# A change to a kernel

A Trainium2 kernel in Tile. Each change is traced through the code before it is run; then its result is given, and at the end why.

## The inputs

From the reference program:

~~~python
D_MODEL = 1024
BATCH = 1
SEQ = 1024
DEPTH = 1
DEC_BATCH = 8
DEC_SEQ = 1
PAST_LEN = 8192
PAGE_SIZE = 128
S5_WIDTH = D_MODEL // 2
S5_GROUP = 16
S5_GROUPS = S5_WIDTH // S5_GROUP
S5_STATE = 64
DT_MIN = 1e-3
DT_MAX = 1e-1
RWKV_HEAD = 64
RWKV_WIDTH = D_MODEL // 2
RWKV_HEADS = RWKV_WIDTH // RWKV_HEAD
W_LORA = 64
A_LORA = 64
G_LORA = 128
N_SHIFT = 3 * RWKV_WIDTH + W_LORA + A_LORA + G_LORA
RWKV_SPLITS = (RWKV_WIDTH, 2 * RWKV_WIDTH, 3 * RWKV_WIDTH, 3 * RWKV_WIDTH + W_LORA, 3 * RWKV_WIDTH + W_LORA + A_LORA)
N_IN = S5_WIDTH + N_SHIFT + 2 * D_MODEL
D_FF = 128 * ((8 * D_MODEL // 3 + 127) // 128)
N_MOD = 9
NORM_EPS = 1e-6
GN_EPS = 64e-5
kernel_name = 'hybrid_s5_rwkv7_macaron_adaln_step'
_first_inputs = setup_inputs
_narrow_inputs = setup_inputs
~~~

The reference program's inputs, by name, type and shape:

~~~text
x_prompt: float32 [1, 1024, 1024]
x_sample: float32 [8, 1, 1024]
c_prompt: float32 [1, 1024]
c_sample: float32 [8, 1024]
state_s5_re: float32 [8, 32, 64]
state_s5_im: float32 [8, 32, 64]
state_wkv: float32 [8, 8, 64, 64]
state_shift: float32 [8, 1792]
w_ada: float32 [1024, 9216]
b_ada: float32 [9216]
g_ffn1: float32 [1024]
g_mix: float32 [1024]
g_ffn2: float32 [1024]
g_final: float32 [1024]
ffn1_w1: float32 [1024, 2816]
ffn1_w3: float32 [1024, 2816]
ffn1_w2: float32 [2816, 1024]
ffn2_w1: float32 [1024, 2816]
ffn2_w3: float32 [1024, 2816]
ffn2_w2: float32 [2816, 1024]
w_in: float32 [1024, 4352]
mu_shift: float32 [1792]
s5_lam_re: float32 [32, 64]
s5_lam_im: float32 [32, 64]
s5_log_dt: float32 [32]
s5_b_re: float32 [32, 64, 16]
s5_b_im: float32 [32, 64, 16]
s5_c_re: float32 [32, 16, 64]
s5_c_im: float32 [32, 16, 64]
s5_d: float32 [512]
s5_glu_v: float32 [512, 1024]
s5_glu_g: float32 [512, 1024]
rwkv_w0: float32 [512]
rwkv_w2: float32 [64, 512]
rwkv_a0: float32 [512]
rwkv_a2: float32 [64, 512]
rwkv_g2: float32 [128, 512]
rwkv_k_k: float32 [512]
rwkv_k_a: float32 [512]
rwkv_r_k: float32 [8, 64]
rwkv_ln_w: float32 [512]
rwkv_ln_b: float32 [512]
rwkv_proj: float32 [512, 1024]
w_out: float32 [1024, 1024]
~~~

## The kernel

This version passes the check below. Parts that the changes do not touch are left out, as marked.

~~~python
import math
from contextlib import ExitStack
from itertools import chain, cycle
import numpy as np
import concourse.bacc as bacc
import concourse.bass as bass
import concourse.tile as tile
from concourse import mybir
from concourse.bass_utils import run_bass_kernel_spmd
F32 = mybir.dt.float32
F32R = mybir.dt.float32r
I32 = mybir.dt.int32
U32 = mybir.dt.uint32
AF = mybir.ActivationFunctionType
ALU = mybir.AluOpType
AX = mybir.AxisListType
PSUM = bass.MemoryType.PSUM
DRAM = bass.MemoryType.DRAM
P = 128
D = 1024
KD = D // P
NP = 1024
NB = 8
T = NP + NB
CH = T // 3
LP = NP - 2 * CH
FF = 2816
NF = FF // P
NORM_EPS = 1e-6
GN_EPS = 64e-5
HS = (slice(0, 64), slice(64, 128))
CF = (("ident", P), ("ones", P), ("bones", P), ("su", 64), ("ui", 64), ("up", P), ("i64", 64))
CF_W = sum(w for _, w in CF)
# ... lines 34 to 50 left out
def cs(c):
    return slice(c * CH, (c + 1) * CH)
class Net:
    def __init__(self, tc, ins, outs, ctx):
        self.tc = tc
        self.nc = tc.nc
        self.i = ins
        self.o = outs
        self.io = {**ins, **outs}
        self.ctx = ctx
        self.n = 0
        self.gates = {}
        self.a = {}
    def nm(self, s):
        self.n += 1
        return f"{s}_{self.n}"
    def pool(self, ctx, name, bufs=1, space=None, side=None):
        kw = dict(name=name, bufs=bufs)
        if space is not None:
            kw["space"] = space
        if space is not DRAM:
            kw["reuse_waits"] = "tile"
        if side is not None:
            kw["side"] = side
        return ctx.enter_context(self.tc.tile_pool(**kw))
    def t(self, pool, shape, tag, dt=F32, bufs=None):
        kw = {} if bufs is None else {"bufs": bufs}
        return pool.tile(list(shape), dt, name=self.nm(tag), tag=tag, **kw)
# ... lines 79 to 97 left out
    def split(self, hi, lo, src):
        nc = self.nc
        nc.scalar.copy(hi, src)
        nc.vector.tensor_sub(lo, src, hi.bitcast(F32))
    def wload(self, *srcs, pool=None):
        nc = self.nc
        wp, nw, rp, nr = pool or (self.wp if isinstance(self.wp, tuple) else next(self.wp))
        shape = [P] + list(srcs[0].shape[1:])
        n = shape[1]
        if len(srcs) > 1:
            shape[1] *= len(srcs)
        raw = self.t(rp or self.wp[0], shape, "wr", bufs=nr)
        hi = self.t(wp, shape, "wh", F32R, bufs=nw)
        lo = self.t(wp, shape, "wl", F32R, bufs=nw)
        for q, src in enumerate(srcs):
            nc.sync.dma_start(raw if len(srcs) == 1 else raw[:, q * n:(q + 1) * n], src)
        self.split(hi, lo, raw)
        return hi, lo
    def wcols(self, w, j, n=P, pool=None):
        return self.wload(w[:, j * n:(j + 1) * n].rearrange("(k p) f -> p k f", p=P), pool=pool)
    def dense(self, terms, c, cols=None, pt=None, ends=(True, True)):
        nc = self.nc
        cols = cs(c) if cols is None else cols
        n = cols.stop - cols.start
        pt = self.t(self.pp, [P, n], next(self.banks)) if pt is None else pt
        last = len(terms) - 1 if ends[1] else -1
        for q, (wh, wl, xh, xl) in enumerate(terms):
            nc.tensor.matmul(pt, wh, xh[:, cols], start=q == 0 and ends[0], stop=False)
            nc.tensor.matmul(pt, wh, xl[:, cols], start=False, stop=False)
            nc.tensor.matmul(pt, wl, xh[:, cols], start=False, stop=q == last)
        return pt
    def dense_first(self, ws, xh, xl, c, mid=None):
        nc = self.nc
        pts = [self.t(self.pp, [P, CH], next(self.banks)) for _ in ws]
        cols, last = cs(c), KD - 1
        for k in range(KD):
            if mid is not None and k == KD // 2:
                mid()
            for pt, (wh, wl) in zip(pts, ws):
                nc.tensor.matmul(pt, wh[:, k], xh[k][:, cols], start=k == 0, stop=False)
                nc.tensor.matmul(pt, wh[:, k], xl[k][:, cols], start=False, stop=False)
                nc.tensor.matmul(pt, wl[:, k], xh[k][:, cols], start=False, stop=k == last)
        return pts
    def tr(self, out, in_):
        k = in_.shape[0]
        self.nc.tensor.transpose(out, in_, self.ident[:k, :k])
    def ada_init(self, sp):
        nc, cp = self.nc, self.cp
        c9 = self.t(sp, [P, D], "xin", bufs=3)[0:9]
        nc.scalar.dma_start(c9[0:1, :], self.i["c_prompt"])
        nc.scalar.dma_start(c9[1:9, :], self.i["c_sample"])
        nc.scalar.activation(c9, c9, AF.Silu)
        ba = self.t(sp, [72, P], "ba")
        nc.scalar.dma_start(ba, self.i["b_ada"].rearrange("(m p) -> m p", p=P))
        gn = self.t(sp, [32, P], "gn")
        for q, g in enumerate(("g_ffn1", "g_mix", "g_ffn2", "g_final")):
            nc.scalar.dma_start(gn[8 * q:8 * q + 8, :], self.i[g].rearrange("(m p) -> m p", p=P))
        cT = self.t(cp, [P, KD, 32], "cT")
        nc.vector.memset(cT, 0.0)
        pt = self.t(self.pp, [P, KD, 9], "mm")
        for k in range(KD):
            self.tr(pt[:, k, :], c9[:, k * P:(k + 1) * P])
        nc.vector.tensor_copy(cT[:, :, 0:9], pt)
        self.cT = cT
        pt = self.t(self.pp, [P, 104], "mm")
        self.tr(pt[:, 0:72], ba)
        self.tr(pt[:, 72:104], gn)
        vb = self.t(cp, [P, 104], "vb")
        nc.vector.tensor_copy(vb, pt)
        self.bada = vb[:, 0:72]
        self.gn = vb[:, 72:104]
        self.mod = self.t(cp, [P, 72, 9], "mod")
    def ada_steps(self, strips, pool):
        nc = self.nc
        w = self.i["w_ada"]
        ng = len(strips)
        pt = self.t(self.pp, [P, 512], "ada")
        for k in range(KD):
            for g, c0 in enumerate(strips):
                wt = self.t(pool, [P, 512], "wada")
                nc.sync.dma_start(wt, w[k * P:(k + 1) * P, c0:c0 + 512])
                nc.tensor.matmul(pt[32 * g:32 * g + 32, :], self.cT[:, k, :], wt, start=k == 0, stop=k == KD - 1)
            if k < KD - 1:
                yield
        m = 32 * ng
        row = self.t(pool, [P, 512], "adarow", bufs=1)
        nc.vector.tensor_copy(row[:m], pt[:m])
        pq = self.t(self.pp, [P, 4, P], "ada")
        for q in range(4):
            self.tr(pq[:, q, :m], row[:m, q * P:(q + 1) * P])
        for g, c0 in enumerate(strips):
            m0 = c0 // P
            nc.vector.tensor_add(
                self.mod[:, m0:m0 + 4, :], pq[:, :, 32 * g:32 * g + 9],
                self.bada[:, m0:m0 + 4].unsqueeze(2).to_broadcast([P, 4, 9]))
        yield
    def norm_params(self, q, ks):
        nc = self.nc
        a = self.a[q]
        n = ks.stop - ks.start
        sc = self.mod[:, 24 * q + 8 + ks.start:24 * q + 8 + ks.stop, :]
        nc.vector.scalar_tensor_tensor(
            a[:, ks, :], sc, 1.0, self.gn[:, 8 * q + ks.start:8 * q + ks.stop].unsqueeze(2).to_broadcast([P, n, 9]),
            op0=ALU.add, op1=ALU.mult)
    def gate_params(self, q, mul):
        nc = self.nc
        if q not in self.gates:
            g = self.gates[q] = self.t(self.cp, [P, 8, 9], f"modG{q}")
            nc.vector.tensor_scalar(g, self.mod[:, 24 * q + 16:24 * q + 24, :], mul, None, op0=ALU.mult)
        return self.gates[q]
    def rsqrt(self, pt, scale, eps_col, pool, floor=None, n=CH, m=P, tmp=None, nv=1):
        nc = self.nc
        sfx = "" if n == CH else str(n)
        v = self.t(pool, [P, n], "rs_v" + sfx, bufs=3 if n == 1 else nv)[:m]
        y, a = (self.t(pool, [P, n], tmp or tag + sfx, bufs=1 if tmp is None and n > 1 else 3)[:m] for tag in ("rs_y", "rs_a"))
        if floor is None:
            e = self.eps[:m, eps_col:eps_col + 1]
            nc.vector.tensor_scalar(v, pt, scale, e, op0=ALU.mult, op1=ALU.add)
        else:
            nc.vector.tensor_scalar(v, pt, floor, None, op0=ALU.max)
        self.root(v, y, a)
        return v
    def root(self, v, y, a):
        nc = self.nc
        nc.scalar.activation(y, v, AF.Abs_reciprocal_sqrt)
        nc.vector.tensor_mul(a, y, y)
        nc.vector.scalar_tensor_tensor(a, a, -0.5, v, op0=ALU.mult, op1=ALU.mult)
        nc.vector.scalar_tensor_tensor(v, a, 1.5, y, op0=ALU.add, op1=ALU.mult)
    def square_chunk(self, h, c, pool):
        nc = self.nc
        acc = [None, None]
        for k in range(KD):
            sq = self.t(pool, [P, CH], "ss_sq" if k > 1 else f"ss_{k}", bufs=3 if k > 1 else 1)
            nc.scalar.activation(sq, h[k][:, cs(c)], AF.Square)
            if k < 2:
                acc[k] = sq
            else:
                nc.vector.tensor_add(acc[k % 2], acc[k % 2], sq)
        return acc
    def rstd_chunk(self, acc, pool, tag="mm", nv=1):
        nc = self.nc
        pt = self.t(self.pp, [P, CH], tag)
        for z in range(2):
            nc.tensor.matmul(pt, self.ones, acc[z], start=z == 0, stop=z == 1)
        return self.rsqrt(pt, 1.0 / D, 0, pool, tmp="ss_sq", nv=nv)
    def norm_apply(self, h, q, c, rs, xh, xl, pool, nt):
        nc, v = self.nc, self.nc.vector
        sh, a = self.mod[:, 24 * q:24 * q + 8, :], self.a[q]
        n = LP if c == 2 else CH
        ts = {}
        if c == 2:
            smp = self.t(pool, [P, KD, NB], "nm_s", bufs=1)
            for k in range(KD):
                nc.gpsimd.tensor_mul(smp[:, k], h[k][:, NP:], rs[:, n:])
            nc.gpsimd.tensor_mul(smp, smp, a[:, :, 1:9])
            nc.gpsimd.tensor_add(smp, smp, sh[:, :, 1:9])
        for k in range(KD + 1):
            if k < KD:
                t = ts[k] = self.t(pool, [P, CH], "nm_t", bufs=nt)
                x = h[k][:, cs(c)]
                v.scalar_tensor_tensor(t[:, :n], x[:, :n], a[:, k, 0:1], rs[:, :n], op0=ALU.mult, op1=ALU.mult)
                nc.scalar.activation(xh[k][:, cs(c)][:, :n], t[:, :n], AF.Identity, bias=sh[:, k, 0:1])
            if k:
                k, t = k - 1, ts.pop(k - 1)
                hi, lo = xh[k][:, cs(c)], xl[k][:, cs(c)]
                v.scalar_tensor_tensor(lo[:, :n], t[:, :n], sh[:, k, 0:1], hi[:, :n].bitcast(F32),
                                       op0=ALU.add, op1=ALU.subtract)
                if c == 2:
                    self.split(hi[:, n:], lo[:, n:], smp[:, k])
    def norm_steps(self, h, q, pool, params=True, nt=2, nv=1):
        self.a[q] = self.t(self.cp, [P, 8, 9], f"modA{q}")
        if params:
            self.norm_params(q, slice(0, 8))
        rs, sq = {}, {}
        def square(c):
            sq[c] = self.square_chunk(h, c, pool)
        def scale(c, tag):
            rs[c] = self.rstd_chunk(sq.pop(c), pool, tag, nv)
        return square, scale, lambda c, xh, xl: self.norm_apply(h, q, c, rs.pop(c), xh, xl, pool, nt)
    def resid(self, h, hin, pt, g, d, c):
        nc = self.nc
        np_ = LP if c == 2 else CH
        c0 = c * CH
        nc.vector.scalar_tensor_tensor(
            h[d][:, c0:c0 + np_], pt[:, :np_], g[:, d, 0:1], hin[d][:, c0:c0 + np_],
            op0=ALU.mult, op1=ALU.add)
        if c == 2:
            tm = self.t(self.cp, [P, NB], "resid_s", bufs=4)
            nc.vector.tensor_mul(tm, pt[:, LP:], g[:, d, 1:9])
            nc.vector.tensor_add(h[d][:, NP:], tm, hin[d][:, NP:])
    def ffn(self, h, q, w1, w3, w2, xh, xl, gp, groups, hooks=None, wp2=None, wide=None, wp1=None, ng=3):
        nc = self.nc
        def hidden(a1, a3, gh, gl, c, pts=None):
            p1, p3 = pts or [
                self.dense([(a[0][:, k], a[1][:, k], xh[k], xl[k]) for k in range(KD)], c) for a in (a1, a3)]
            s = self.t(gp, [P, CH], "silu", bufs=2)
            nc.scalar.activation(s, p1, AF.Silu)
            nc.vector.tensor_mul(s, s, p3)
            self.split(gh[:, cs(c)], gl[:, cs(c)], s)
            if hooks is not None:
                next(hooks, None)
        def out(b, gt, c, mid=None):
            g = self.gate_params(q, 0.5)
            for d in range(KD):
                if d == KD // 2 and mid is not None:
                    mid()
                ds_ = slice(d * P, (d + 1) * P)
                p2 = self.dense([(b[e][0][:, ds_], b[e][1][:, ds_], *gt[e]) for e in range(len(gt))], c)
                self.resid(h, h, p2, g, d, c)
        tiles = lambda: [self.t(gp, [P, T], tg, F32R, bufs=ng) for tg in ("gh", "gl")]
        load2 = lambda fs: [self.wload(w2[f * P:(f + 1) * P, :], pool=wp2) for f in fs]
        for fs in groups:
            aw, gt, b = {}, {}, None
            for step in wide or ("H.0", "H.1", "O0", "O1", "O2"):
                mid = None
                if isinstance(step, tuple):
                    step, mid = step
                if callable(step):
                    step()
                elif step[0] == "O":
                    b = b or load2(fs)
                    out(b, [gt[e] for e in range(len(fs))], int(step[1]), mid)
                else:
                    cc, e = step[1:].split(".")
                    if e == "+":
                        for e in (0, 1):
                            if e not in aw:
                                aw[e] = self.wcols(w1, fs[e]), self.wcols(w3, fs[e])
                                gt[e] = tiles()
                        pts = self.dense_first([*aw[0], *aw[1]], xh, xl, int(cc), mid)
                        for e in (0, 1):
                            hidden(*aw[e], *gt[e], int(cc), pts[2 * e:2 * e + 2])
                        continue
                    for e in (range(len(fs)) if e == "*" else (int(e),)):
                        if e not in aw:
                            aw[e] = self.wcols(w1, fs[e]), self.wcols(w3, fs[e], pool=wp1 if e else None)
                            gt[e] = tiles()
                        for c in (range(3) if cc == "" else (int(cc),)):
                            hidden(*aw[e], *gt[e], c)
    def load_x(self, h, g, pool):
        nc = self.nc
        xt = []
        n = 3 if g < 2 else 2
        for j in range(n):
            x = self.t(pool, [P, D], "xin", bufs=3)
            r0 = (3 * g + j) * P
            nc.sync.dma_start(x, self.i["x_prompt"][0, r0:r0 + P, :])
            xt.append(x)
        m = n * P
        if g == 2:
            xs = self.t(pool, [NB, D], "xin", bufs=3)
            nc.sync.dma_start(xs, self.i["x_sample"].rearrange("b s d -> (b s) d"))
            xt.append(xs)
            m += NB
        for k in range(KD):
            pt = self.t(self.pp, [P, 3 * P], "mm")
            for j, x in enumerate(xt):
                self.tr(pt[:, j * P:j * P + x.shape[0]], x[:, k * P:(k + 1) * P])
            dst = h[k][:, 3 * g * P:3 * g * P + m]
            if k % 2:
                nc.vector.tensor_copy(dst, pt[:, :m])
            else:
                nc.scalar.copy(dst, pt[:, :m])
    def final_out(self, h, c, pool, gf):
        nc, v = self.nc, self.nc.vector
        for t0 in range(c * CH, (c + 1) * CH, P):
            n = min(P, (c + 1) * CH - t0)
            m = min(n, NP - t0)
            ss = self.t(pool, [P, 2], "f_ss", bufs=3)[:n]
            pts = []
            for half in range(2):
                pt = self.t(self.pp, [P, 4, P], "mm")[:n]
                for j in range(4):
                    self.tr(pt[:, j, :], h[half * 4 + j][:, t0:t0 + n])
                pts.append(pt.rearrange("p j t -> p (j t)"))
                sq = self.t(pool, [P, 512], "f_sq", bufs=1)[:n]
                nc.scalar.activation(sq, pts[-1], AF.Square, accum_out=ss[:, half:half + 1])
            v.tensor_add(ss[:, 0:1], ss[:, 0:1], ss[:, 1:2])
            rs = self.rsqrt(ss[:, 0:1], 1.0 / D, 0, pool, n=1, m=n)
            for half in range(2):
                fs = slice(512 * half, 512 * half + 512)
                y = self.t(pool, [P, 512], "yout", bufs=4)[:n]
                if half:
                    nc.scalar.activation(y, pts[half], AF.Copy, scale=rs)
                    nc.gpsimd.tensor_mul(y, y, gf[:n, fs])
                else:
                    v.scalar_tensor_tensor(y, pts[half], rs, gf[:n, fs], op0=ALU.mult, op1=ALU.mult)
                nc.sync.dma_start(self.o["y_prompt"][0, t0:t0 + m, fs], y[:m])
                if m < n:
                    nc.sync.dma_start(self.o["y_sample"].rearrange("b s d -> (b s) d")[:, fs], y[m:])
    def exp_small(self, out, x, pool, n):
        nc = self.nc
# ... lines 390 to 428 left out
    def cmul(self, ore, oim, are, aim, bre, bim, t1, eng=None):
        e = eng or self.nc.vector
        e.tensor_mul(ore, are, bre)
        e.tensor_mul(t1, aim, bim)
        e.tensor_sub(ore, ore, t1)
        e.tensor_mul(oim, are, bim)
        e.tensor_mul(t1, aim, bre)
        e.tensor_add(oim, oim, t1)
    def s5_prep(self, sp):
# ... lines 438 to 503 left out
        bsrc = self.t(sp, [P, 2, 16, 16], "bsrc")
        for z, nm in enumerate(("s5_b_re", "s5_b_im")):
            nc.sync.dma_start(bsrc[:, z], i[nm].rearrange("(gp g2) n c -> (g2 n) gp c", g2=2))
        bb = self.t(sp, [P, 2, 16, 16], "bb")
        tb = self.t(sp, [P, 16, 16], "tb")
        bc = lambda a: a.unsqueeze(2).to_broadcast([P, 16, 16])
        self.cmul(bb[:, 0], bb[:, 1], bc(kre), bc(kim), bsrc[:, 0], bsrc[:, 1], tb)
        cT = self.t(sp, [P, 2, 16, 16], "cTs")
        for z, nm in enumerate(("s5_c_re", "s5_c_im")):
            src = i[nm].rearrange("g c n -> (g c) n")
            for qd in range(4):
                craw = self.t(sp, [P, 64], "craw", bufs=2)
# ... lines 516 to 524 left out
        for g in range(16):
# ... lines 526 to 545 left out
            for g2 in range(2):
                pk = self.t(self.pp, [16, P], "ada")
                rows = slice(64 * g2, 64 * g2 + 64)
                for z in range(2):
                    nc.tensor.matmul(pk, bb[rows, z, g, :],
# ... lines 551 to 565 left out
    def s5_quarter(self, qd, X, Xs, us, Z, h0, zs, dbc, pool, tag):
        nc, v = self.nc, self.nc.vector
        gs = slice(4 * qd, 4 * qd + 4)
        bp = self.t(pool, [P, 4, 2, P], "q_bp")
        co = self.t(pool, [P, 4, 2, 9, 16], "q_co")
# ... lines 571 to 589 left out
        S = self.t(pool, [P, 4, 2, 144], "q_S")
        for gp in range(4):
# ... lines 592 to 597 left out
        R = self.t(pool, [P, 4, 2, P], "q_R")
# ... lines 599 to 607 left out
        for gp in range(4):
# ... lines 609 to 611 left out
        H = self.t(pool, [P, 4, 2, P + 1], "q_H")
# ... lines 613 to 633 left out
        py = [self.t(self.pp, [P, 4, P], tag) for _ in range(2)]
        rows = (slice(0, 64), slice(64, 128))
        mm = lambda *a, **kw: nc.tensor.matmul(*a, skip_group_check=True, **kw)
        for g2 in range(2):
            for gp in range(4):
                g = 2 * gp + g2
                mm(py[g2][:, gp, :], uT[:, g, 0:P], mi[:, g, :], start=gp == 0, stop=False)
        for gp in range(4):
            for z in range(2):
                for g2 in range(2):
                    r = rows[g2]
                    mm(py[g2][:, gp, :], H[r, gp, z, 0:P], co[r, gp, z, 1:9, :].rearrange("p t c -> p (t c)"),
                       start=False, stop=z == 1)
        for g2 in range(2):
# ... lines 648 to 654 left out
        for g2 in range(2):
            for gp in range(4):
                g = 2 * gp + g2
                mm(pz[g2][:, gp, :], uT[:, g, 128:136], mi[:, g, 0:16], start=gp == 0, stop=False)
        for gp in range(4):
            for z in range(2):
                for g2 in range(2):
                    r = rows[g2]
                    mm(pz[g2][:, gp, :], h0q[r, z, gp, :], co[r, gp, z, 1, :], start=False, stop=z == 1)
        for g2 in range(2):
            v.tensor_mul(zq[:, g2], xsq[:, g2], dq[0:NB, g2])
# ... lines 666 to 668 left out
    def s5_mix(self, X, usT, zout, pool, tag="mm"):
# ... lines 670 to 674 left out
        h0 = self.t(pool, [P, 2, NB, 16], "s5_h0", bufs=1)
        for z, nm in enumerate(("state_s5_re", "state_s5_im")):
            hr = self.t(pool, [P, P], "s5_hr", bufs=1)
            nc.scalar.dma_start(hr, i[nm].rearrange("b (gp g2) n -> (b gp) (g2 n)", g2=2))
            pt = self.t(self.pp, [P, P], tag)
            self.tr(pt, hr)
# ... lines 681 to 696 left out
        Z = self.t(pool, [P, 8, 512], "s5_Z", bufs=1)
        for qd in range(4):
            self.s5_quarter(qd, X, Xs, us, Z, h0, zs, dbc, pool, tag)
        for ct in range(4):
            z = self.t(pool, [P, T], "s5_z", bufs=1)
            for hf in range(2):
                pt = self.t(self.pp, [P, 4, P], tag)
                for q in range(4):
                    self.tr(pt[:, q, :], Z[:, hf * 4 + q, ct * P:(ct + 1) * P])
                nc.scalar.copy(z[:, 0:NP].rearrange("p (q t) -> p t q", t=8)[:, hf * 4:hf * 4 + 4, :], pt)
            pt = self.t(self.pp, [P, NB], tag)
            self.tr(pt, zs[:, ct * P:(ct + 1) * P])
# ... lines 709 to 719 left out
    def rw_init(self, rows, keep, tag):
        nc, v, i = self.nc, self.nc.vector, self.i
        for q, nm in enumerate(("rwkv_w0", "rwkv_a0", "rwkv_k_k", "rwkv_k_a", "rwkv_ln_w", "rwkv_ln_b")):
            nc.sync.dma_start(rows[4 * q:4 * q + 4, :], i[nm].rearrange("(p c) -> p c", c=P))
        nc.sync.dma_start(rows[24:28, :], i["rwkv_r_k"].rearrange("(p h) c -> p (h c)", h=2))
        pt = self.t(self.pp, [P, 28], tag)
# ... lines 726 to 729 left out
        self.rv = {n: vec[:, 4 * q:4 * q + 4] for q, n in
                   enumerate(("w0", "a0", "kk", "ka", "lnw", "lnb", "rk", "ka1"))}
        wa2 = self.t(keep, [P, T], "rw_wa2")[:, 0:1024].rearrange("p (z f) -> p z f", z=2)
        nc.gpsimd.memset(wa2, 0.0)
# ... lines 734 to 738 left out
    def rw_clear(self, pool):
        nc = self.nc
        zero = self.t(pool, [64, 4, 64], "kf", bufs=2)
        nc.gpsimd.memset(zero, 0.0)
        for tri in self.sInv:
            for x in tri[1:]:
                for h in range(2):
                    nc.sync.dma_start(self.inv_half(x, h), zero)
    def rw_lora(self, wad, gd):
        nc = self.nc
        nc.scalar.activation(wad[0:64, :], wad[0:64, :], AF.Tanh)
        nc.scalar.activation(gd, gd, AF.Sigmoid)
        self.wad, self.sgd = wad, gd
    @staticmethod
    def inv_half(x, h):
        return x.rearrange("(j h r) -> j h r", j=4, h=2)[:, h, 0:4096].rearrange("j (p c) -> p j c", c=64)
    @staticmethod
    def inv_diag(x):
        return x.rearrange("(q r) -> q r", r=1040)[:, 0:1024].rearrange("q (t s) -> q t s", s=64)[:, :, 0:16]
    def rw_decay(self, sw, tmp, r, exps):
        nc, v = self.nc, self.nc.vector
        one = self.ones[:, 0:1]
        nc.scalar.activation(sw, sw, AF.Tanh, scale=0.5 * math.exp(-0.5))
        nc.scalar.activation(r, sw, AF.Square)
        nc.scalar.activation(tmp, r, AF.Square)
# ... lines 764 to 773 left out
    def rw_part(n):
        pp, qd = divmod(n, 8)
        return slice(128 * qd, 128 * qd + 128), [(2 * pp + a, slice(128 * a, 128 * a + 128)) for a in range(2)]
# ... lines 777 to 796 left out
        def scan(dst):
            def f(e, r):
                v.memset(dst[:, :, 0:1], 0.0)
                v.tensor_mul(dst[:, :, 1:65], c3(e), c3(r))
                fl = dst.rearrange("p c t -> p (c t)")
                v.tensor_tensor_scan(fl, fl, self.first, 0.0, op0=ALU.mult, op1=ALU.add)
            return f
# ... lines 804 to 819 left out
    def rw_solve(self, n, q, pool):
        nc, v, gp = self.nc, self.nc.vector, self.nc.gpsimd
# ... lines 822 to 828 left out
        R = self.t(pool, [P, 4, 2, 64], "R", bufs=1)
        W = self.t(pool, [P, 4, 2, 2, 64], "W", bufs=4)
# ... lines 831 to 897 left out
    def rw_quad(self, n, sv, pool):
# ... lines 899 to 914 left out
        WS = self.t(pool, [P, 4, P], "WS", bufs=2)
# ... lines 916 to 919 left out
        SUV = self.t(pool, [P, 4, 2, 2, 64], "SUV", bufs=2)
# ... lines 921 to 926 left out
        X, Y = sv["X"], sv["Y"]
        i64 = self.k["i64"].unsqueeze(1).to_broadcast([P, 4, 64])
        def prod(l, r, to=HS):
            pt = self.t(self.pp, [P, 4, 64], "qd")
            for j in range(4):
                for hs, t in zip(HS, to):
                    nc.tensor.matmul(pt[t, j], l[hs, j], r[hs, j], start=True, stop=True)
            return pt
# ... lines 935 to 941 left out
        Y = Y2
        return dict(W=sv["W"], WS=WS, rs=sv["rs"], Y=Y, SUV=SUV, dT=sv["dT"], bon=bon)
    def rw_chain(self, m, nxt, pool):
        nc, v = self.nc, self.nc.vector
        py = self.t(self.pp, [P, 2, 4, 64], "y")
        pc = self.t(self.pp, [P, 4, 2, 64], "ch")
        mm = nc.tensor.matmul
        SUV, W, WS, Y, rs = (m[x] for x in ("SUV", "W", "WS", "Y", "rs"))
        hh = list(zip(range(2), HS, HS[::-1]))
        for c in range(2):
# ... lines 952 to 972 left out
            for a, j in js:
                for h, hs, op in hh:
                    mm(py[hs, 0, j], W[:, j, 1, h], SUV[:, j, h, 1], start=c == 0 and a == 0, stop=False,
                       skip_group_check=True)
            for a, j in js:
                for h, hs, op in hh:
                    mm(py[hs, 0, j], rs[hs, j], SUV[hs, j, h, 0], start=False, stop=True, skip_group_check=True)
        return py
    def rw_tail(self, n, py, bon, pool):
        nc, v = self.nc, self.nc.vector
        tok, pairs = self.rw_part(n)
        s1 = self.t(pool, [P, 4], "t_s1")
        bc = lambda x: x.unsqueeze(2).to_broadcast([P, 4, 64])
        v.reduce_sum(s1, py[:, 0], axis=AX.X)
        v.tensor_scalar(s1, s1, 1.0 / 64, None, op0=ALU.mult)
        y = self.t(pool, [P, 4, 64], "t_y")
        v.tensor_sub(y, py[:, 0], bc(s1))
        sq = self.t(pool, [P, 4, 64], "t_o", bufs=1)
        nc.scalar.activation(sq, y, AF.Square)
# ... lines 992 to 1002 left out
        for p, ts in pairs:
            nc.scalar.activation(o[:, ts], pt[:, ts], AF.Identity, scale=self.rv["lnw"][:, p:p + 1],
                                 bias=self.rv["lnb"][:, p:p + 1])
        v.tensor_add(o, o, bon)
# ... lines 1007 to 1011 left out
    def rw_run(self, pool):
        nc, v = self.nc, self.nc.vector
        q, sv, mq = {}, {}, {}
        def quad(n):
            mq[n] = self.rw_quad(n, sv.pop(n), pool)
            if n % 8 == 0:
                for h, hs in enumerate(HS):
                    for a in range(2):
                        v.memset(mq[n]["SUV"][hs, 2 * a, h, 0], 0.0)
# ... lines 1021 to 1023 left out
        for s in range(-6, 16):
# ... lines 1025 to 1048 left out
            if s >= 0:
                for _ in tail:
                    pass
            if n < 16:
                q[n] = next(prep)
# ... lines 1054 to 1069 left out
    def rw_sample_vectors(self, pool):
        nc, v = self.nc, self.nc.vector
        smp = slice(NP, T)
        sm = self.sm = self.t(pool, [P, 12, NB, 4], "sm")
        mx = self.t(pool, [P, 3, 4, NB], "smm")
# ... lines 1075 to 1084 left out
        for p in range(4):
            pc = slice(p * P, (p + 1) * P)
            for z in range(2):
                nc.tensor.matmul(pt[:, z, p], self.wa2[:, z, pc], self.wad[:, smp], start=True, stop=True)
        perm = lambda x: x.rearrange("p a b -> p b a")
        v.tensor_add(sw, perm(pt[:, 0]), bc("w0"))
        v.tensor_add(b, perm(pt[:, 1]), bc("a0"))
        nc.scalar.activation(sw, sw, AF.Sigmoid)
        nc.scalar.activation(b, b, AF.Sigmoid)
# ... lines 1094 to 1115 left out
    def rw_sample(self, pool, keep):
        nc, v = self.nc, self.nc.vector
        smp = slice(NP, T)
        nkk, dec, b, kp, r, vv, kf, sw, tmp, e, y, bon = (self.sm[:, q] for q in range(12))
        fl = lambda x: x.rearrange("p a b -> p (a b)")
        bc = lambda x: self.rv[x].unsqueeze(1).to_broadcast([P, NB, 4])
        perm = lambda x: x.rearrange("p a b -> p b a")
        ps = lambda shape: self.t(self.pp, shape, self.stag)
        st = lambda nm: self.io[nm].rearrange("b h i j -> (b h) (i j)")
        S = []
        for ib in range(2):
# ... lines 1127 to 1139 left out
        for ib in range(2):
            si = S[ib]
            i16 = slice(16 * ib, 16 * ib + 16)
            row = lambda q: vec[:, q].unsqueeze(1).to_broadcast([P, 16, 64])
            col = lambda x: x.unsqueeze(2).to_broadcast([P, 16, 64])
# ... lines 1145 to 1213 left out
    def rwkv_tiles(self, js, xh, xl, pool, dst=None, after=None, offset=0, woff=0):
        nc, v = self.nc, self.nc.vector
        with self.tc.high_priority(offset=woff):
            ws = [self.wcols(self.i["w_in"], 4 + j) for j in js]
        for c in range(3):
            pts = self.dense_first(ws, xh, xl, c) if len(js) == 3 else None
            for q, (j, w) in enumerate(zip(js, ws)):
                pt = pts[q] if pts else self.dense([(w[0][:, k], w[1][:, k], xh[k], xl[k]) for k in range(KD)], c)
                with self.tc.high_priority(offset=offset):
                    cur = self.t(pool, [P, CH + 1], "gate")
                    if c == 0:
# ... lines 1225 to 1228 left out
                    if c < 2:
                        v.tensor_copy(self.edge[:, j:j + 1], cur[:, CH:])
                    to = (dst or {}).get(j)
                    d = self.t(pool, [P, CH + 1], "gate")[:, 0:CH] if to is None else to[:, cs(c)]
                    n = LP if c == 2 else CH
# ... lines 1234 to 1238 left out
                    if to is None:
                        nc.sync.dma_start(self.sMix[j][:, cs(c)], d)
                if after is not None:
                    after(c, q)
    def shift_out(self, pool):
        nc = self.nc
        for j in range(0, 14, 2):
            so = self.t(pool, [P, CH], "silu", bufs=2)[0:9, 0:256]
            pt = self.t(self.pp, [9, 2, P], "mm")
            for q in range(2):
                self.tr(pt[:, q, :], self.last[:, j + q, :])
            nc.scalar.copy(so.rearrange("b (j c) -> b j c", c=P), pt)
            nc.sync.dma_start(self.o["shift_prompt"][:, j * P:(j + 2) * P], so[0:1])
            nc.sync.dma_start(self.o["shift_sample"][:, j * P:(j + 2) * P], so[1:9])
    def s5_in(self, xh, xl, X, usT, pool):
# ... lines 1254 to 1259 left out
        def proj(cols):
            pt = self.t(self.pp, [P, 512], "mm")
            for k in range(KD):
                a, b = xh[k][:, cols], xl[k][:, cols]
                nc.tensor.matmul(pt, a, ws[k][0], start=k == 0, stop=False)
                nc.tensor.matmul(pt, a, ws[k][1], start=False, stop=False)
                nc.tensor.matmul(pt, b, ws[k][0], start=False, stop=k == KD - 1)
            return pt
        for s in range(8):
            pt = proj(slice(s, NP, 8))
            nc.scalar.copy(X[:, :, s, :], pt.rearrange("p (g c) -> p g c", c=16))
        pt = proj(slice(T - P, T))
        us = self.t(pool, [P, 512], "s5_us", bufs=1)
        v.tensor_copy(us, pt)
        pq = self.t(self.pp, [P, 4, P], "mm")
        for ct in range(4):
            self.tr(pq[:, ct, :], us[:, ct * P:(ct + 1) * P])
        v.tensor_copy(usT, pq[:, :, P - NB:])
    def gate_tiles(self, js, xh, xl, pool, after=None, hooks=None, woff=0):
        nc = self.nc
        with self.tc.high_priority(offset=woff):
            ws = [self.wcols(self.i["w_in"], 18 + j) for j in js]
        for c in range(3):
            for j, w in zip(js, ws):
# ... lines 1284 to 1286 left out
                nc.sync.dma_start(self.sGate[j][:, cs(c)], g)
                if hooks is not None:
                    next(hooks, None)
            if after is not None:
                after(c)
    def glu_load(self, d):
        col = lambda nm: self.i[nm][:, d * P:(d + 1) * P].rearrange("(k p) f -> p k f", p=P)
        return self.wload(col("s5_glu_v"), col("s5_glu_g"))
    def glu_tile(self, d, w, z, pool, pool2=None, hooks=None):
        nc, v = self.nc, self.nc.vector
        hi, lo = w
        for c in range(3):
# ... lines 1299 to 1301 left out
            pv = self.dense([(hi[:, k], lo[:, k], *z[k]) for k in range(4)], c)
            ga = self.t(pool2 or pool, [P, CH + 1], "gate")[:, 0:CH]
            nc.sync.dma_start(ga, self.sGate[d][:, cs(c)])
            v.tensor_mul(sg, sg, pv)
            v.tensor_mul(sg, sg, ga)
            (nc.gpsimd if pool2 else nc.sync).dma_start(self.sMs[d][:, cs(c)], sg)
            if hooks is not None:
                next(hooks, None)
    def merge(self, h, o, mtile, pools, wps, before, after, half):
        nc, v = self.nc, self.nc.vector
        g = self.gate_params(1, 1.0)
        ms, b = [], []
        for d in range(KD):
            if d % 2 == 0:
                w = self.wcols(self.i["rwkv_proj"], d // 2, 2 * P)
            hi, lo = (x[:, :, d % 2 * P:d % 2 * P + P] for x in w)
            mh, ml = mtile(d), mtile(d)
# ... lines 1319 to 1329 left out
            if d in (1, 3):
                b = [self.wload(self.i["w_out"][e * P:(e + 1) * P, :], pool=wps[1]) for e in (d - 1, d)]
                for c in range(3):
                    for e in range(KD):
                        ds_ = slice(e * P, (e + 1) * P)
                        p2 = self.dense([(w[0][:, ds_], w[1][:, ds_], *m) for w, m in zip(b, ms)], c)
                        self.resid(h, h, p2, g, e, c)
                ms = []
        bs = []
        for hf in range(2):
            fs = slice(512 * hf, 512 * hf + 512)
            for d in (4, 6):
                hi, lo = self.wload(*(self.i["w_out"][e * P:(e + 1) * P, fs].unsqueeze(1) for e in (d, d + 1)), pool=wps[hf])
                bs += [(hi[:, q], lo[:, q]) for q in range(2)]
        for hf in range(2):
            b = bs[4 * hf:4 * hf + 4]
            col = lambda e: [(w[0][:, e * P:(e + 1) * P], w[1][:, e * P:(e + 1) * P], *m) for w, m in zip(b, ms)]
            for c in range(3):
                if (hf, c) == (0, 0):
                    pts = [self.t(self.pp, [P, CH], next(self.banks)) for _ in range(4)]
                    for q in (slice(0, 2), slice(2, 4)):
                        for e in range(4):
                            self.dense(col(e)[q], c, pt=pts[e], ends=(q.start == 0, q.stop == 4))
                for e in range(4):
                    if hf == 1 and e == 3:
                        half(c)
                    p2 = pts[e] if (hf, c) == (0, 0) else self.dense(col(e), c)
                    self.resid(h, h, p2, g, 4 * hf + e, c)
                if hf == 1:
                    after(c)
class PsumTags:
    def __init__(self, net, ctx, name, bufs):
        self.pool = net.pool(ctx, name, 1, PSUM)
        self.bufs = bufs
    def tile(self, shape, dt, name=None, tag=None):
        return self.pool.tile(shape, dt, name=name, tag=tag, bufs=self.bufs[tag])
def hybrid_step(tc, ins, outs):
    with ExitStack() as ctx:
        N = Net(tc, ins, outs, ctx)
        nc = tc.nc
        N.consts()
        N.dp = N.pool(ctx, "scratch", 1, DRAM)
        N.sMix = [N.t(N.dp, [P, T], f"sMix{j}") for j in range(12)]
        N.sGate = [N.t(N.dp, [P, T], f"sGate{j}") for j in range(16)]
        N.sMs = [N.t(N.dp, [P, T], f"sMs{j}") for j in range(8)]
        N.sInv = [[N.t(N.dp, [32 * 1040], f"sInv{j}{z}") for z in range(3)] for j in range(4)]
        N.sS = N.t(N.dp, [64, 384], "sS")
        sH = [N.t(N.dp, [P, T], f"sH{k}") for k in range(KD)]
        sZ = [N.t(N.dp, [P, T], f"sZ{k}") for k in range(4)]
        sO = N.sO = [N.t(N.dp, [P, T], f"sO{k}") for k in range(4)]
        xp = N.pool(ctx, "x")
        def xtiles(side):
            return [N.t(xp, [P, T], f"x{side}", F32R, bufs=8) for _ in range(8)]
        s1, bg, nm = ExitStack(), ExitStack(), ExitStack()
        w1 = N.pool(s1, "w1")
        N.wp = w1, 3, w1, 2
        N.banks = cycle(["mm"])
        N.pp = PsumTags(N, s1, "pp1", {"mm": 6, "ada": 2})
        hp = N.pool(s1, "h1")
        h = [N.t(hp, [P, T], f"h{k}") for k in range(KD)]
        ml = N.pool(ctx, "mixv", side="right")
        adap = N.pool(bg, "ada", 6, side="right")
        xh, xl = xtiles("a"), xtiles("b")
        lp, np_ = N.pool(nm, "ld", 1, side="right"), N.pool(nm, "nm1", side="right")
        gp = N.pool(s1, "g1")
        w123 = lambda n: [ins[f"ffn{n}_w{j}"] for j in (1, 3, 2)]
        groups = [(f, f + 1) for f in range(0, NF, 2)]
        N.ada_init(lp)
        N.load_x(h, 0, lp)
        square, scale, apply = N.norm_steps(h, 0, np_, params=False, nt=3, nv=2)
        for hf in range(2):
            for _ in N.ada_steps([hf * 512, 1024 + hf * 512], adap):
                pass
            N.norm_params(0, slice(4 * hf, 4 * hf + 4))
            if hf == 0:
                square(0)
                scale(0, "mm")
                N.load_x(h, 1, lp)
        def chunk(c):
            def f():
                if c == 2:
                    N.load_x(h, 2, lp)
                square(c)
                scale(c, "mm")
                apply(c, xh, xl)
            return f
        def background():
            for _ in range(3):
                yield
            for q, _ in enumerate(N.ada_steps([2048, 2560], adap)):
                if q % 3 == 2:
                    yield
            for r in range(3):
                yield from N.ada_steps([3072 + 2048 * r + 512 * q for q in range(4)], adap)
            N.mix_init(ml, s5p)
            yield from N.s5_prep(s5p)
        hooks = background()
        apply(0, xh, xl)
        N.ffn(h, 0, *w123(1), xh, xl, gp, groups[:1], hooks, wide=(
            "H0.0", chunk(1), "H1.0", chunk(2), "H2.0", "H.1", "O0", "O1", "O2"))
        nm.close()
        s5p = N.pool(bg, "s5p", side="right")
        N.ffn(h, 0, *w123(1), xh, xl, gp, groups[1:-1], hooks)
        for _ in hooks:
            pass
        bg.close()
        s2 = ExitStack()
        mp = N.pool(s2, "mix", 4, side="right")
        w2 = N.pool(s2, "w2", side="right")
        w1x = N.pool(s1, "w1x", side="right"), 1, None, 2
        square, scale, apply = N.norm_steps(h, 1, N.pool(s1, "nm2"))
        N.ffn(h, 0, *w123(1), xh, xl, gp, groups[-1:], wp2=(w2, 2, None, 2), wp1=w1x, wide=(
            "H0.*", "O0", lambda: square(0), "H1.0", lambda: scale(0, "ada"), lambda: apply(0, xh, xl), "H1.1",
            "O1", lambda: square(1), "H2.0", lambda: scale(1, "ada"), "H2.1",
            "O2", lambda: square(2), lambda: apply(1, xh, xl)))
        N.mix_src = lambda p, w, tok: N.sMix[w * 4 + p][:, tok]
        def late(c, q):
            if (c, q) == (0, 1):
                scale(2, "ada")
                apply(2, xh, xl)
                for k in range(KD):
                    nc.sync.dma_start(sH[k], h[k])
        N.rwkv_tiles((4, 0, 8), xh, xl, mp, after=late)
        s1.close()
        w2 = w2, 2, N.pool(s2, "w2r", side="right"), 1
        N.wp = w2
        wl = N.pool(s2, "lora", side="right")
        wad = N.t(wl, [P, T], "wad")
        gd = N.t(wl, [P, T], "gd")
        with ExitStack() as st:
            N.pp = PsumTags(N, st, "pp2", {"mm": 4, "s5": 4})
            with ExitStack() as s5:
                sp = N.pool(s5, "s5")
                X = N.t(sp, [P, 32, 8, 16], "s5_X")
                usT = N.t(sp, [P, 4, NB], "s5_usT")
                with ExitStack() as s5w:
                    N.rwkv_tiles((12, 13), xh, xl, mp, {12: wad, 13: gd})
                    w5 = N.pool(s5w, "w5")
                    N.wp = w5, 5, w5, 2
                    N.rw_lora(wad, gd)
                    N.rw_init(N.t(mp, [P, CH + 1], "gate")[0:28, 0:P], wl, "mm")
                    N.s5_in(xh, xl, X, usT, N.pool(s5w, "s5i"))
                    N.wp = w2
                N.s5_mix(X, usT, lambda ct, z: nc.sync.dma_start(sZ[ct], z), N.pool(s5, "s5m"), "s5")
            for q in (5, 1, 9, 6, 2, 10):
                N.rwkv_tiles((q,), xh, xl, mp, offset=30000)
        sp = ExitStack()
        N.pp = PsumTags(N, sp, "pp3", {"mm": 2, "sv": 2, "qd": 2, "ch": 1, "y": 1})
        with ExitStack() as st:
            rp = N.pool(st, "rw")
            N.rw_clear(rp)
            mark = tc.tile_snap_priority()
            for q in (7, 3, 11):
                N.rwkv_tiles((q,), xh, xl, mp, offset=30000, woff=30000)
            with tc.high_priority(offset=tc.tile_snap_priority() - mark + 10000):
                N.rw_run(rp)
        for j in range(14):
            N.gate_tiles((j,), xh, xl, mp, woff=tc.tile_snap_priority() - mark + 20000)
        def reload(tiles, src, c):
            for k in range(4):
                raw = N.t(mp, [P, CH + 1], "gate")[:, 0:CH]
                nc.sync.dma_start(raw, src[k][:, cs(c)])
                N.split(tiles[2 * k][:, cs(c)], tiles[2 * k + 1][:, cs(c)], raw)
        def reload_z(c):
            with tc.high_priority(offset=30000):
                reload(xh, sZ, c)
        N.banks = cycle(["mm", "sv", "mm", "qd"])
        mg = N.pool(s2, "mg", 3, side="right")
        st = ExitStack()
        N.stag = "ch"
        hooks = chain(N.rw_sample_vectors(wl), N.rw_sample(N.pool(st, "sm", side="right"), wl))
        next(hooks)
        N.gate_tiles((14, 15), xh, xl, mp, reload_z, hooks)
        z, o = (list(zip(x[0::2], x[1::2])) for x in (xh, xl))
        gw = {0: N.glu_load(0)}
        def glu(d, pool2=None):
            if d + 1 < KD:
                gw[d + 1] = N.glu_load(d + 1)
            N.glu_tile(d, gw.pop(d), z, mp, pool2, hooks)
        for d in range(2):
            glu(d)
        sp.close()
        N.banks = cycle(["mm"])
        N.pp = PsumTags(N, ctx, "pp4", {"mm": 7, "sm": 1})
        N.stag = "sm"
        for c in range(2):
            reload(xl, sO, c)
        for d in range(2, KD - 1):
            glu(d, mg)
        for _ in hooks:
            pass
        st.close()
        reload(xl, sO, 2)
        glu(KD - 1, mg)
        w3 = N.pool(ctx, "w3")
        w3 = w3, 2, w3, 1
        hp = N.pool(ctx, "h3")
        h = [N.t(hp, [P, T], f"h3{k}") for k in range(KD)]
        load_h = lambda: [nc.sync.dma_start(h[k], sH[k]) for k in range(KD)]
        with ExitStack() as nm:
            square, scale, apply = N.norm_steps(h, 2, N.pool(nm, "nm3"))
            new = []
            def norm3(c):
                if not new:
                    new.extend((xtiles("b"), xtiles("a")))
                scale(c, "sm")
                apply(c, *new)
            with ExitStack() as st:
                m3 = N.pool(st, "m3", 5)
                old = iter(("wad", "gd", "rw_wa2"))
                def mt(d):
                    if d < 4:
                        return N.t(xp, [P, T], "xa", F32R, bufs=8)
                    tag = next(old, None)
                    return N.t(m3, [P, T], "m3", F32R) if tag is None else N.t(wl, [P, T], tag, F32R)
                N.merge(h, o, mt, (mp, mg), (w2, w3), load_h, square, lambda c: norm3(0) if c == 1 else None)
            s2.close()
            xh, xl = new
            wp = [N.pool(ctx, f"wF2{q}", side="right") for q in range(2)]
            N.wp = cycle([(wp[q], 2, wp[0], 2) for q in (0, 0, 1, 1)])
            N.ffn(h, 2, *w123(2), xh, xl, N.pool(nm, "g20"), groups[:1], wp2=w3, ng=2, wide=(
                ("H0.+", lambda: norm3(1)), ("H1.+", lambda: norm3(2)), "H2.*", "O0", "O1", "O2"))
        gp = N.pool(ctx, "g2")
        N.ffn(h, 2, *w123(2), xh, xl, gp, groups[1:-1], wp2=w3)
        N.shift_out(gp)
        fp = N.pool(ctx, "fin")
        gf = N.t(fp, [P, D], "gf")
        nc.sync.dma_start(gf, ins["g_final"].rearrange("(o c) -> o c", o=1).to_broadcast([P, D]))
        fin = lambda c: lambda: N.final_out(h, c, fp, gf)
        N.ffn(h, 2, *w123(2), xh, xl, gp, groups[-1:], wp2=w3, wide=(
            "H0.*", "H1.*", "O0", "H2.0", fin(0), "H2.1", "O1", fin(1), "O2", fin(2)))
_OUTS = (
    ("y_prompt", (1, NP, D)), ("y_sample", (NB, 1, D)),
# ... lines 1563 to 1567 left out
def kernel(**inputs):
    arrays = {n: np.ascontiguousarray(a) for n, a in inputs.items()}
    arrays["k_cf"] = host_consts()
    nc = bacc.Bacc("TRN2", target_bir_lowering=False, num_devices=1)
    ins = {n: nc.dram_tensor(n, a.shape, mybir.dt.from_np(a.dtype), kind="ExternalInput").ap()
           for n, a in arrays.items()}
    outs = {n: nc.dram_tensor(n, s, F32, kind="ExternalOutput").ap() for n, s in _OUTS}
    with tile.TileContext(nc) as tc:
        hybrid_step(tc, ins, outs)
    res = run_bass_kernel_spmd(nc, [arrays], core_ids=[0])
    r = res.results[0]
    return tuple(np.asarray(r[n]) for n, _ in _OUTS)
~~~

## The check

Each version is built for the chip and then run in the instruction-level simulator with its race detector on. The run must end, and the outputs must be finite and agree with the reference within bounds. A version can fail by a data race, a semaphore race, a deadlock, NaN or inf, wrong values, a read of memory that it has not written, or a refusal by the build. The simulator fills memory that was never written with NaN and refuses most reads of bytes that still belong to an earlier tile. Tile gives a tile its slot at its first write; tiles of one tag take their slots in the order in which the code first writes them, while other ready work may be reordered; a deadlock over slots is found when the kernel is built.

## Change 1, to the kernel above

~~~diff
--- before.py
+++ after.py
@@ -285,7 +285,7 @@
             tm = self.t(self.cp, [P, NB], "resid_s", bufs=4)
             nc.vector.tensor_mul(tm, pt[:, LP:], g[:, d, 1:9])
             nc.vector.tensor_add(h[d][:, NP:], tm, hin[d][:, NP:])
-    def ffn(self, h, q, w1, w3, w2, xh, xl, gp, groups, hooks=None, wp2=None, wide=None, wp1=None, ng=3):
+    def ffn(self, h, q, w1, w3, w2, xh, xl, gp, groups, hooks=None, wp2=None, wide=None, wp1=None, ng=3, pre=None):
         nc = self.nc
         def hidden(a1, a3, gh, gl, c, pts=None):
             p1, p3 = pts or [
@@ -307,7 +307,7 @@
         tiles = lambda: [self.t(gp, [P, T], tg, F32R, bufs=ng) for tg in ("gh", "gl")]
         load2 = lambda fs: [self.wload(w2[f * P:(f + 1) * P, :], pool=wp2) for f in fs]
         for fs in groups:
-            aw, gt, b = {}, {}, None
+            aw, gt, b = pre or {}, {}, None
             for step in wide or ("H.0", "H.1", "O0", "O1", "O2"):
                 mid = None
                 if isinstance(step, tuple):
@@ -328,12 +328,14 @@
                         for e in (0, 1):
                             hidden(*aw[e], *gt[e], int(cc), pts[2 * e:2 * e + 2])
                         continue
-                    for e in (range(len(fs)) if e == "*" else (int(e),)):
+                    by_k = e[-1] == "+"
+                    for e in (range(len(fs)) if e == "*" else (int(e[0]),)):
                         if e not in aw:
                             aw[e] = self.wcols(w1, fs[e]), self.wcols(w3, fs[e], pool=wp1 if e else None)
+                        if e not in gt:
                             gt[e] = tiles()
                         for c in (range(3) if cc == "" else (int(cc),)):
-                            hidden(*aw[e], *gt[e], c)
+                            hidden(*aw[e], *gt[e], c, self.dense_first(aw[e], xh, xl, c) if by_k else None)
     def load_x(self, h, g, pool):
         nc = self.nc
         xt = []
@@ -1391,24 +1393,27 @@
         adap = N.pool(bg, "ada", 6, side="right")
         xh, xl = xtiles("a"), xtiles("b")
         lp, np_ = N.pool(nm, "ld", 1, side="right"), N.pool(nm, "nm1", side="right")
-        gp = N.pool(s1, "g1")
         w123 = lambda n: [ins[f"ffn{n}_w{j}"] for j in (1, 3, 2)]
         groups = [(f, f + 1) for f in range(0, NF, 2)]
         N.ada_init(lp)
         N.load_x(h, 0, lp)
         square, scale, apply = N.norm_steps(h, 0, np_, params=False, nt=3, nv=2)
-        for hf in range(2):
-            for _ in N.ada_steps([hf * 512, 1024 + hf * 512], adap):
-                pass
-            N.norm_params(0, slice(4 * hf, 4 * hf + 4))
-            if hf == 0:
-                square(0)
-                scale(0, "mm")
-                N.load_x(h, 1, lp)
+        aw = {}
+        with ExitStack() as a0:
+            ada0 = N.pool(a0, "ada0", 12)
+            for hf in range(2):
+                for _ in N.ada_steps([hf * 512, 1024 + hf * 512], ada0):
+                    pass
+                N.norm_params(0, slice(4 * hf, 4 * hf + 4))
+                if hf == 0:
+                    square(0)
+                    scale(0, "mm")
+                    aw[0] = N.wcols(ins["ffn1_w1"], 0), N.wcols(ins["ffn1_w3"], 0)
+        w1x = N.pool(nm, "w1x0"), 1, None, 2
+        aw[1] = N.wcols(ins["ffn1_w1"], 1), N.wcols(ins["ffn1_w3"], 1, pool=w1x)
         def chunk(c):
             def f():
-                if c == 2:
-                    N.load_x(h, 2, lp)
+                N.load_x(h, c, lp)
                 square(c)
                 scale(c, "mm")
                 apply(c, xh, xl)
@@ -1425,9 +1430,10 @@
             yield from N.s5_prep(s5p)
         hooks = background()
         apply(0, xh, xl)
-        N.ffn(h, 0, *w123(1), xh, xl, gp, groups[:1], hooks, wide=(
-            "H0.0", chunk(1), "H1.0", chunk(2), "H2.0", "H.1", "O0", "O1", "O2"))
+        N.ffn(h, 0, *w123(1), xh, xl, N.pool(nm, "g10"), groups[:1], hooks, pre=aw, ng=2, wide=(
+            "H0.0+", chunk(1), "H0.1", "H1.0", chunk(2), "H2.0", "H1.1", "H2.1", "O0", "O1", "O2"))
         nm.close()
+        gp = N.pool(s1, "g1")
         s5p = N.pool(bg, "s5p", side="right")
         N.ffn(h, 0, *w123(1), xh, xl, gp, groups[1:-1], hooks)
         for _ in hooks:
~~~

### Trace

1. The hunks, in order.
 - `ffn` gains `pre=None`.
 - `aw` starts as `pre or {}`; `gt` still starts empty.
 - The plain `H` branch sets `by_k = e[-1] == "+"`, takes `int(e[0])`, fills `gt[e]` under its own test, and may pass `self.dense_first(aw[e], xh, xl, c)` to `hidden` (PSUM tag `mm`).
 - `gp = N.pool(s1, "g1")` moves below `nm.close()`.
 - The first two `ada_steps` rounds use a new left pool `ada0` (12 bufs), closed after the loop. `aw[0]` is loaded there, and `N.load_x(h, 1, lp)` leaves the loop.
 - `aw[1]` is loaded, its second strip through a new left pool `w1x0` with one `wh` and one `wl`.
 - `chunk(c)` loads `x` for every c.
 - Group 0 uses pool `g10` with `ng=2` and a new step order.

2. Step strings. `"H0.0+"[1:].split(".")` gives cc="0", e="0+". The test `e == "+"` is false, so the plain branch runs with `by_k` true and `int("0")` = 0. `"H1.1"` gives cc="1", e="1", `by_k` false. Later forms: `"H.0"` gives cc="" and c in 0..2; `"H0.*"` takes `range(len(fs))`; `"H0.+"` takes the earlier branch and `continue`s. All are still parsed as before.

3. Does a preloaded `aw` leave `gt[e]` unset? For e=0 at the first step `e not in aw` is false, but `e not in gt` is true, so `gt[0] = tiles()`. At "H0.1" `gt[1]` is made likewise. Groups without `pre` fill both. `pre` serves only `groups[:1]`, so no second group inherits stale weights.

4. Operand shapes of `dense_first(aw[e], ...)`. `aw[0]` is a pair of (hi, lo), which `zip(pts, ws)` unpacks as `pt, (wh, wl)`. `wh[:, k]` is [128,128], `xh[0][:, 0:344]` is [128,344], and the output of 344 fp32 is 1376 bytes, inside one 2 KiB bank. Two `mm` tiles are live together.

 Two groups are open at once: k=0 starts pt0, then pt1, and k=7 stops each. The Trainium skill's PSUM page says a `first_mm` clears bits across the whole bank × quadrants written. The two tiles hold different banks, since PSUM tiles are padded to one, so neither start clears the other. Per tile the order is wh·xh, wh·xl, wl·xh for k=0..7, as in `dense`, so the sums are the same.

5. Does any chunk read columns of `h` that have not been loaded? CH = 1032//3 = 344. `load_x(h,0)` writes 0..384; chunk 0 reads 0..344 in `square(0)` and `apply(0)`. `chunk(1)` first calls `load_x(h,1)`, writing 384..768, then reads 344..688. `chunk(2)` calls `load_x(h,2)`: two prompt tiles and 8 sample rows, writing 768..1032, then reads 688..1032. Each read is covered by writes earlier in the code.

 `xh` columns: "H0.0+" and "H0.1" read chunk 0, after `apply(0, xh, xl)`. "H1.0" follows `chunk(1)`, "H2.0" follows `chunk(2)`, and "H1.1" and "H2.1" come last. `gt[e]` is complete in all three column ranges before O0.

6. `mod` and `a`: hf=0 writes mod 0..3 and 8..11, then `norm_params` for k 0..3; hf=1 writes 4..7 and 12..15, then k 4..7. `apply(0)` comes after both. `square(0)` and `scale(0)` need only `h`, `ones` and `eps`.

7. Hook count. `out` calls `gate_params(0, 0.5)`, which reads mod 16..23, written by the background's `ada_steps([2048, 2560])`. If fewer `hidden` calls came before O0, that read would be traced before its write. Calls 1 to 3 stop at the three bare yields. Call 4 runs to q=2, call 5 to q=5, and call 6 passes q=6 and q=7 (the adds into `mod`) and stops in the next round. The new list has H0.0+, H0.1, H1.0, H2.0, H1.1, H2.1: six calls, all before O0. The write therefore comes first, on the sixth call. `s5p` is not touched this early: the three rounds of four strips remain.

8. Weight slots. `N.wp = w1, 3, w1, 2`. First writes of `wh` in `w1`: aw[0].w1, aw[0].w3, aw[1].w1, filling 3 slots. aw[1].w3 goes to `w1x0`, with bufs 1 and one tile. Its `raw` comes from `rp or self.wp[0]`, that is `w1` with tag `wr` and 2 bufs, the same count as elsewhere. `wr` slots free after each `split`.

 At O0, `load2` makes two `wh`. The first takes aw[0].w1's slot and the second aw[0].w3's, both last read in H2.0, earlier in the code. The next group's first strip takes aw[1].w1's slot, last read in H2.1; the next takes the first `b` slot, last read in O2. No tile waits for a reader that comes after it.

9. Other tags. `xin` has 3 slots: c9 then three x tiles; the third reuses c9's after its transposes. `chunk(1)` and `chunk(2)` reuse them after the transposes of the previous load. `rs_v` has nv=2: `scale(2)` reuses rs[0], last read in `apply(0)`. `ada` holds 2 banks: a `pt` kept across yields and then its `pq`. `mm` holds 6, of which `dense_first` needs 2; its inputs come from norm work on Vector and Scalar that has already received its one `mm` tile in `scale`. With `g10`, `gh` and `gl` need two each and have two. No cycle over slots is found.

10. `ada0` and what follows it. Its `wada` tiles are read by matmuls and `adarow` by transposes, all before `a0` closes. `w1x0` and `g10` then take the same left addresses, and Tile orders their first writes after the old tiles' readers. Nothing in `ada0` depends on aw[1], so that wait runs one way only. `adap` remains on the right and is first written by the background.

11. Pool nesting. Left: w1, h1, then ada0 opened and closed, then w1x0, g10. Right: mixv, ada, ld, nm1. `nm.close()` pops g10, w1x0, nm1, ld, each on top of its side. Then g1 opens above h1 and s5p above ada. Later `s1` pops w1x, nm2, g1, h1, w1 in stack order. The later rebinding of `w1x` meets no pending use of the first one.

12. Space, since the new sum lies near the old one. Old `g1` beside ld and nm1: 6 × 4128 + 2 × 1376 = 27,520 bytes. New w1x0 + g10: 2 × 4096 + 4 × 4128 + 2 × 1376 = 8192 + 16,512 + 2752 = 27,456 bytes. `ada0`: 12 × 2048 + 2048 = 26,624 bytes. Both are under the old figure, and the sizes are multiples of 32. The other pools keep their tags and counts, so the peak does not grow.

13. Engine rules. The added matmuls write PSUM from SBUF operands in F32R, and the extra `wload` uses the same Scalar copy and Vector subtract on SBUF. No GpSimd instruction touching PSUM is added. The left-out lines of `s5_prep` and `mix_init` run only in later hooks, whose count is unchanged.

14. Weighing. The riskiest access is the `gate_params(0, 0.5)` read at O0, closed by the sixth hook call, followed by the reuse of `wh` slots by `load2`, closed by H2.0 preceding O0. No fault was found in values, order, slots or space. The forecast is that the version passes; the remaining doubt is the builder's handling of `ada0` reuse.

Verdict before the run: it passes the check (chance of passing: 88 in 100).

### Result

The version passed the check. It also gave the right result on a Trainium2 chip.

## Why change 1 passed

A near version deadlocked:

~~~text
DeadlockException: Deadlock detected!
Tile wr_391_1802 (needed by I-1805, InstDMACopy from kernel.py::113) is waiting for a slot of tag 'wr' of pool 'w1' (bufs=2); all of that tag's slots are held by wr_362_1587, wr_388_1796.
Tile wh_363_1588 (needed by I-1591, InstTensorCopy from kernel.py::100) is waiting for a slot of tag 'wh' of pool 'w1' (bufs=3); all of that tag's slots are held by wh_331_1367, wh_334_1373, wh_360_1582.
If the tiles on a line above must be live at the same time, raise bufs= for their tag or give some of them another tag.
  line 1581, in kernel: with tile.TileContext(nc) as tc:
~~~

From that version to this one:

~~~diff
--- before.py
+++ after.py
@@ -286,5 +286,5 @@
             nc.vector.tensor_mul(tm, pt[:, LP:], g[:, d, 1:9])
             nc.vector.tensor_add(h[d][:, NP:], tm, hin[d][:, NP:])
-    def ffn(self, h, q, w1, w3, w2, xh, xl, gp, groups, hooks=None, wp2=None, wide=None, wp1=None, ng=3, aw=None):
+    def ffn(self, h, q, w1, w3, w2, xh, xl, gp, groups, hooks=None, wp2=None, wide=None, wp1=None, ng=3, pre=None):
         nc = self.nc
         def hidden(a1, a3, gh, gl, c, pts=None):
@@ -308,5 +308,5 @@
         load2 = lambda fs: [self.wload(w2[f * P:(f + 1) * P, :], pool=wp2) for f in fs]
         for fs in groups:
-            aw, gt, b = aw or {}, {}, None
+            aw, gt, b = pre or {}, {}, None
             for step in wide or ("H.0", "H.1", "O0", "O1", "O2"):
                 mid = None
@@ -1431,5 +1431,5 @@
         hooks = background()
         apply(0, xh, xl)
-        N.ffn(h, 0, *w123(1), xh, xl, N.pool(nm, "g10"), groups[:1], hooks, aw=aw, ng=2, wide=(
+        N.ffn(h, 0, *w123(1), xh, xl, N.pool(nm, "g10"), groups[:1], hooks, pre=aw, ng=2, wide=(
             "H0.0+", chunk(1), "H0.1", "H1.0", chunk(2), "H2.0", "H1.1", "H2.1", "O0", "O1", "O2"))
         nm.close()
~~~

The easiest place to break is the reset of the weight cache. `ffn` fills `aw` inside `for fs in groups:`, and `if e not in aw` skips the load when a key is present. In the passing version `aw, gt, b = pre or {}, {}, None` never rebinds `pre`. For `groups[1:-1]`, `pre` is None, so every group starts with an empty `aw`. The preloaded dictionary goes only to `groups[:1]`, a single group.

The near version wrote `aw or {}` over its own parameter. After the first group of `groups[1:-1]` that name holds a full dictionary, so the next group loads no `w1` or `w3` strips and reads the old ones again.

The message fits. wh_331, wh_334 and wh_360 hold all three `wh` slots of `w1`, and wh_363 waits for a fourth. They are likely aw[0].w1, aw[0].w3, aw[1].w1 and aw[1].w3 of one group. Reuse by later groups delays the release of the first three past work that needs wh_363. wr_362 and wr_388 then keep both `wr` slots; wr_388 and the waiting wr_391 are likely the two `load2` strips.

The rule of three slots and their holders comes from the code and the message. The near version gave no program; its stale weights are not run.

The trace in hindsight. The forecast was right. Step 3 decided it: `pre` reaches only `groups[:1]`, and groups without it fill both entries. Step 8's slot walk then holds: aw[0]'s slots go to `load2` after H2.0, and aw[1].w1's slot goes to the next group after H2.1.

Step 11 is false on one order: "`s1` pops w1x, nm2". `nm2` is entered after `w1x`, so it closes first. The pools lie on opposite sides, so the finding stands.

Recounted and right: six hook calls before O0, and 27,520, 27,456 and 26,624 bytes. The result settles step 14's doubt about reuse of the `ada0` space for this build. Step 13 set aside the left-out lines of `s5_prep` and `mix_init` by their unchanged place in the hooks.

To carry over. When a per-group cache gains a preloaded start, check that the loop builds it from a name it does not rebind; otherwise later groups keep the first group's tiles live and their slots may never free.
